# A change to a kernel

A Trainium2 kernel in raw Bass. Each change is traced through the code before it is run; then its result is given, and at the end why.

## The inputs

From the reference program:

~~~python
D_MODEL = 1024
BATCH = 1
SEQ = 512
DEPTH = 2
CTX_LEN = 256
GRID_W = 64
N_BRANCH = 4
BRANCH_WIDTH = 256
RET_HEADS = 4
RET_DK = 64
RET_DV = 64
RET_CHUNK = 128
RET_THETA = 10000.0
GLA_HEADS = 4
GLA_DK = 64
GLA_DV = 64
GLA_RANK = 16
GLA_TAU = 16.0
GLA_CHUNK = 64
GQA_HEADS = 4
GQA_KV_HEADS = 2
GQA_DH = 64
DIFF_HEADS = 4
DIFF_DQK = 32
DIFF_DV = 64
Q_BLOCK = 128
ROPE_THETA = 10000.0
D_FF = 2816
CONV_W = 3
RMS_EPS = 1e-6
IN_WIDTH = sum(w for _, w in IN_SPLITS)
kernel_name = 'hybrid_parallel_ret_gla_gqa_diff_convffn'
_drawn_inputs = setup_inputs
def setup_inputs(seed: int = 0) -> dict:
    key = jax.random.key(seed)
    ks = iter(jax.random.split(key, 32))
    def nrm(shape, s):
        return jax.random.normal(next(ks), shape, jnp.float32) * s
    L = DEPTH
    ret_logit = jnp.log(2.0 ** (5.0 + jnp.arange(RET_HEADS, dtype=jnp.float32)) - 1.0)
    return {
        'x': nrm((BATCH, SEQ, D_MODEL), 1.0),
        'c': nrm((BATCH, D_MODEL), 1.0),
        'ctx': nrm((BATCH, CTX_LEN, D_MODEL), 1.0),
        'c_ctx': nrm((D_MODEL,), 1.0),
        'w_mod': nrm((L, D_MODEL, 6 * D_MODEL), 0.5 * D_MODEL ** -0.5),
        'b_mod': nrm((L, 6 * D_MODEL), 0.02),
        'norm1': 1.0 + nrm((L, D_MODEL), 0.02),
        'norm2': 1.0 + nrm((L, D_MODEL), 0.02),
        'w_in': nrm((L, D_MODEL, IN_WIDTH), D_MODEL ** -0.5),
        'ret_decay': ret_logit[None, None, :] + nrm((L, 2, RET_HEADS), 0.1),
        'gla_gate_up': nrm((L, 2, GLA_RANK, GLA_HEADS * GLA_DK), GLA_RANK ** -0.5),
        'gla_gate_b': nrm((L, 2, GLA_HEADS * GLA_DK), 0.1),
        'gla_norm': 1.0 + nrm((L, GLA_DV), 0.02),
        'gqa_qnorm': 1.0 + nrm((L, GQA_DH), 0.02),
        'gqa_knorm': 1.0 + nrm((L, GQA_DH), 0.02),
        'dif_qnorm': 1.0 + nrm((L, DIFF_DQK), 0.02),
        'dif_knorm': 1.0 + nrm((L, DIFF_DQK), 0.02),
        'dif_lambda': nrm((L, 4, DIFF_DQK), 0.1),
        'dif_subln': 1.0 + nrm((L, DIFF_DV), 0.02),
        'w_branch': nrm((L, N_BRANCH, BRANCH_WIDTH, D_MODEL), BRANCH_WIDTH ** -0.5),
        'w_out': nrm((L, D_MODEL, D_MODEL), D_MODEL ** -0.5),
        'w_up': nrm((L, D_MODEL, 2 * D_FF), D_MODEL ** -0.5),
        'conv_w': nrm((L, CONV_W, D_FF), CONV_W ** -0.5),
        'conv_b': nrm((L, D_FF), 0.02),
        'w_down': nrm((L, D_FF, D_MODEL), D_FF ** -0.5),
    }
def setup_inputs(seed=0):
    import zlib
    import numpy as np
    out = dict(_drawn_inputs(seed))
    spreads = {}
    factors = {'norm1': 6.057,
     'norm2': 6.457,
     'gla_gate_b': 7.786,
     'gla_norm': 8.0,
     'gqa_qnorm': 8.0,
     'gqa_knorm': 8.0,
     'dif_qnorm': 8.0,
     'dif_knorm': 8.0,
     'dif_lambda': 8.0,
     'dif_subln': 8.0,
     'conv_b': 8.0}
    for name, (base, spread) in spreads.items():
        noise = np.random.default_rng([zlib.crc32(name.encode()), seed]).standard_normal(out[name].shape)
        drawn = base * np.exp(spread * noise) if base else spread * noise
        out[name] = jnp.asarray(drawn.astype(out[name].dtype))
    for name, factor in factors.items():
        out[name] = (out[name] * factor).astype(out[name].dtype)
    return out
~~~

## The kernel

This version passes the check below. Parts that the changes do not touch are left out, as marked.

~~~python
import itertools
import math
from contextlib import ExitStack
import numpy as np
import concourse.bass as bass
import concourse.mybir as mybir
from concourse.alu_op_type import AluOpType as ALU
F32 = mybir.dt.float32
F32R = mybir.dt.float32r
U8 = mybir.dt.uint8
ACT = mybir.ActivationFunctionType
AX = mybir.AxisListType.X
P = 128
D = 1024
KT = D // P
LAT, CTX = 512, 256
T = LAT + CTX
# ... lines 18 to 23 left out
MODT = 6 * D // P
# ... lines 25 to 66 left out
    ret = rot(np.arange(LAT, dtype=f)[:, None] * freqs, 64)
# ... lines 68 to 84 left out
class Marks:
    def __init__(self):
        self.known, self.at = {}, {}
    def again(self):
        self.known, self.at, self.value = self.at, {}, {}
    def note(self, sem, keys, by):
        self.value[sem] = self.value.get(sem, 0) + by
        for key in keys:
# ... lines 93 to 96 left out
def segs(w):
    return [(0, min(w, LAT))] + ([(LAT, w)] if w > LAT else [])
# ... lines 99 to 109 left out
def slices_behind(l, b, slot):
    groups = columns_between(l)[b]
    return [("msl", l, groups[slot // 2], 2 * (slot % 2) + n) for n in range(2)] if slot // 2 < len(groups) else []
# ... lines 113 to 121 left out
def gate_parts(l, tiles):
    parts = [(g, s, j, WHOLE) for g in tiles for s in range(len(segs(W[l]))) for j in range(2)]
# ... lines 124 to 126 left out
    return gate_tiles(l)[b][:2] if l > 0 and b == "ret" else []
# ... lines 128 to 133 left out
def gate_plan(l, b, steps):
    parts = gate_parts(l, gate_tiles(l)[b][0 if b == "after" else len(opening_tiles(l, b)):])
# ... lines 136 to 138 left out
        parts = [(g, s, j, of) for g, s, j, _ in parts for of in ((BEGUN, ENDED) if s == 0 else (WHOLE,))]
    plan = [[] for _ in range(steps)]
    for n, part in enumerate(parts):
        plan[n * steps // len(parts)].append(part)
# ... lines 143 to 155 stand in the diff
            order += [("g", l, g) for g in gate_tiles(l)[b] if g not in opening_tiles(l, b)]
        order += [("g", l, g) for g in gate_tiles(l)["after"]]
        order += [("wb", l, u) for u in range(KT)]
        order += [("out", l, u) for u in range(KT)]
# ... lines 160 to 172 left out
def is_split(key):
    return key[0] not in ("mod", "msl", "slice", "dctx", "oraw")
def bass_hybrid_backbone(nc, A, out, marks):
    marks.again()
    chunks = weight_chunks()
# ... lines 178 to 181 left out
    with ctx:
        def sb(name, shape, dt=F32):
            return ctx.enter_context(nc.sbuf_tensor(name, shape, dt))
        xT = sb("xT", [P, KT, T])
        hh_at = nc.sbuf_base
        hh = sb("hh", [P, KT, T], F32R)
        hl = sb("hl", [P, KT, T], F32R)
# ... lines 189 to 192 left out
        AREA = (FT + 2) * T
        arena = sb("arena", [P, AREA])
# ... lines 195 to 204 left out
        modv = sb("modv", [P, MODT, 2])
# ... lines 206 to 213 left out
        S = {}
# ... lines 215 to 218 left out
        def at(key):
            name, n = marks.of(key)
            return semaphore(name), n
        def up(name, *keys, by=1):
            marks.note(name, keys, by)
            return semaphore(name), by
# ... lines 225 to 238 left out
        a1 = tiny[:, 64:96].rearrange("p (w k s) -> p w k s", w=2, k=KT)
# ... lines 240 to 249 left out
        def cut(*sizes):
            o, res = scratch0, []
            for s in sizes:
                res.append(arena[:, o:o + s])
# ... lines 254 to 256 left out
        xin = arena[:, 0:6 * D].rearrange("p (t d) -> p t d", t=NT)
        mask_in = arena[:, 6 * D:6 * D + len(LEVELS) * P]
        rows = arena[:, 10 * T + 2 * D:10 * T + 2 * D + 512].rearrange("p (i n) -> p i n", n=P)
        lams = arena[:, 6 * D + len(LEVELS) * P:6 * D + len(LEVELS) * P + DEPTH * 4 * 32]
        sqb = {1: arena[:, FT * T:(FT + 2) * T].rearrange("p (b t) -> p b t", b=2),
               2: arena[:, 0:2 * T].rearrange("p (b t) -> p b t", b=2)}
        LAST_FF = FT * CTX
        sq_late = arena[:, LAST_FF:LAST_FF + 2 * CTX].rearrange("p (b t) -> p b t", b=2)
        def squares_of(l, which, part):
# ... lines 266 to 269 left out
                return sq_late[:, 0], sq_late[:, 1]
            return arena[:, 5 * T:5 * T + CTX], arena[:, 5 * T + CTX:5 * T + 2 * CTX]
        root_at = {(1, 1): arena[:, AREA - T:AREA], (0, 2): arena[:, 2 * T:3 * T], (1, 2): arena[:, 2 * T:3 * T]}
        tb_at = {key: arena[:, o:o + 2 * T].rearrange("p (b t) -> p b t", b=2)
# ... lines 274 to 280 stand in the diff
        tb = arena[:, 3 * T:5 * T].rearrange("p (b t) -> p b t", b=2)
        o_flat, prep_flat = cut(6 * 256, 2 * T)
        o_sb = o_flat.rearrange("p (t c) -> p t c", c=256)
        prep = prep_flat.rearrange("p (b t) -> p b t", b=2)
        logit_out = arena[:, AREA - T:AREA]
        sel = tiny[:, 240:242]
        def columns_out(g):
            return arena[:, 10 * T + 512 * g:10 * T + 512 * (g + 1)] if g < 4 else logit_out[:, 0:512]
# ... lines 289 to 300 left out
        G = {}
# ... lines 302 to 396 left out
        def psum(key, w=1024):
# ... lines 398 to 400 left out
        def _(pe):
            tenant, used, turn, in_third = {}, [0], [0], [None]
            def room(key, *banks):
                old = list(dict.fromkeys(tenant[b] for b in banks if b in tenant))
                for b in banks:
                    tenant[b] = key
# ... lines 407 to 413 stand in the diff
            def product(acc, key, j, hi, lo, x, y, count=KT // 2, first=0, whole=KT, each=None, offset=0):
                wh, wl = w_halves(key, j)
                for k in range(count):
                    n = first + k
                    if each:
                        pe.wait_ge(*at(each(n)))
# ... lines 420 to 427 stand in the diff
                for s, n in room(key, *banks):
                    pe.wait_ge(s, n)
                acc = psum(key)
                ends = segs(width)
                for j in range(2):
                    for x, y in ends:
                        if x == 0:
                            pe.wait_ge(*at(("split", key, j)))
                        mm = product(acc[:, x:y], key, j, hi, lo, x, y, first=KT // 2 * j,
                                     each=each if each and (x == 0) == (each(0)[3] != "second") else None)
# ... lines 438 to 441 left out
            def token_part(l, b, pair, j, t):
                keys, tiles = [("t", l, b, n) for n in pair], NQ[l] if pair[0] >= 2 else NT
                if (j, t) == (0, 0):
# ... lines 445 to 447 left out
                    third = tenant.get(first + 2)
# ... lines 449 to 474 left out
            def rank_projection(l, banks):
# ... lines 476 to 480 left out
                for j in range(2):
                    pe.wait_ge(*at(("split", key, j)))
                    both = w_halves(key, j)[0]
                    for x, y in segs(T):
                        for k in range(KT // 2):
                            n = KT // 2 * j + k
                            pe.matmul(acc[:, x:y], both[:, k], hh[:, n, x:y], start=n == 0, stop=False)
                            mm = pe.matmul(acc[:, x:y], both[:, k], hl[:, n, x:y], start=False, stop=n == KT - 1)
                    mm.then_inc(*up("pe_half", ("half", key, j), *([("full", key)] if j else [])))
            def gate_logits(l, g):
# ... lines 491 to 497 left out
                for i in range(2):
                    t, rank = 2 * g + i, slice(64 * i, 64 * i + 64)
                    mm = pe.matmul(psum(key)[:, 512 * i:512 * i + 512], q[rank, 4, t * P:(t + 1) * P], gate_up[rank], start=True, stop=True)
                mm.then_inc(*up("pe_full", ("full", key)))
            def values_turned(l):
                key = ("tt", l, "gqa", 0)
                for s, n in room(key, 4, 5):
                    pe.wait_ge(s, n)
                pe.wait_ge(*at(("free", ("t", l, "gqa", 0))))
                for t in range(NT):
# ... lines 508 to 514 stand in the diff
                bank = modulation_bank(g)
                if kk == 0:
                    for s, n in room(("ms", g), bank):
                        pe.wait_ge(s, n)
                pe.wait_ge(*at(("landed", key)))
                w = raw(key).rearrange("p (k c) n -> p k (c n)", k=2)
                for i in range(2):
                    k = 2 * kk + i
                    mm = pe.matmul(psum(("ms", g))[32 * (k % 4):32 * (k % 4) + 32, 0:512], cs_wide[:, k], w[:, i], start=k < 4, stop=k >= 4)
                mm.then_inc(*up("pe_raw", ("used", key), *([("full", ("ms", g))] if kk == 3 else [])))
            def modulation_turned(g):
                for s, n in room(("mt", g), modulation_bank(g)):
                    pe.wait_ge(s, n)
                pe.wait_ge(*at(("sel",)))
                for m in range(4):
                    mm = pe.matmul(psum(("mt", g))[:, 2 * m:2 * m + 2], columns_out(g)[:, m * P:(m + 1) * P], sel, start=True, stop=True)
                mm.then_inc(*up("pe_full", ("full", ("mt", g))))
            def sum_of_modulation(l, g, *banks):
# ... lines 533 to 535 left out
                pe.wait_ge(*at(("used", ("slice", l, g, KT - 1))))
# ... lines 537 to 663 left out
            def softmax(l, b):
# ... lines 665 to 678 left out
                def scores_in_fours(t, h):
# ... lines 680 to 685 left out
                    for i, (x, y) in enumerate(key_halves(t)):
                        for m, key in enumerate(keys):
                            if i == 0:
                                rows = slice(lo + 32 * m, lo + 32 * m + 32)
                                qq, kk = q[rows, c, t * P:(t + 1) * P], q[rows, 2 + c, x:y]
                            else:
                                rows = slice((lo ^ 64) + 32 * m, (lo ^ 64) + 32 * m + 32)
                                qq, kk = q_swap[rows, c, t * P:(t + 1) * P], k_swap[rows, c, x - T // 2:y - T // 2]
# ... lines 694 to 763 left out
            def gla(l, turned):
# ... lines 765 to 816 left out
                def level_pair(t, i):
# ... lines 818 to 822 left out
                    for m, key in enumerate(pair):
# ... lines 824 to 828 left out
                        for h in range(4):
                            pb = 64 * (h % 2)
                            lo = 512 * (h % 2) + P * (h // 2)
                            kk = G["kl"][n % 4][pb:pb + 64, h // 2] if n else q[pb:pb + 64, 2 + h // 2, ts]
# ... lines 833 to 875 left out
            def turn_tokens(kind, k):
                key, first = (kind, k), 4 + 2 * (k % 2)
                for s, n in room(key, first, first + 1):
                    pe.wait_ge(s, n)
                acc = psum(key)
                src = xin if kind == "x" else x_scaled
                for t in range(NT):
                    if k == 0:
                        pe.wait_ge(*at((kind + "_in", t)))
                    mm = pe.transpose(acc[:, t * P:(t + 1) * P], src[:, t, k * P:(k + 1) * P], ident)
                mm.then_inc(*up("pe_full", ("full", key)))
# ... lines 887 to 892 left out
            pe.wait_ge(semaphore("rows_in"), 16 * N_ROWS)
            vectors_turned(1)
            vectors_turned(0)
# ... lines 896 to 914 stand in the diff
                def behind(b, slot):
                    for key in slices_behind(l, b, slot):
                        modulation_slices(key)
# ... lines 918 to 926 left out
                for b in ORDER:
                    nf, nt = len(BR[b]["feat"]), len(BR[b]["tok"])
                    lag = 4 if b == "ret" else 2
                    for j in range(nf + lag):
                        slot = j if j < nf else nf + (j - nf) // 2 if j < nf + nt and (j - nf) % 2 == 0 else None
                        if j < nf:
                            each = None
                            if b == "ret" and j == 0:
                                each = lambda k: ("hl", l, 1, "first", k) if l else ("hl", l, 1, k)
                            if b == "ret" and j == BR[b]["nq"] and l > 0:
                                each = lambda k: ("hl", l, 1, "second", k)
# ... lines 938 to 1021 left out
                for j, key in itertools.product(range(2), pair):
                    pe.wait_ge(*at(("split", key, j)))
                    product(psum(key)[:, 0:y], key, j, mh, ml, 0, y, first=KT // 2 * j,
                            each=(lambda k: ("ml", l, 0, k)) if key == pair[0] else None).then_inc(
# ... lines 1026 to 1028 left out
                for u in range(KT):
# ... lines 1030 to 1036 left out
                    mm.then_inc(*up("pe_raw", ("used", key), ("full", key)))
# ... lines 1038 to 1049 left out
                for j in range(2):
                    for k in range(KT // 2):
                        for key in pair:
                            mm = product(psum(key)[:, y:z], key, j, hh, hl, y, z, count=1, first=KT // 2 * j + k, offset=k,
                                         each=lambda k: ("hl", l, 2, "second", k))
# ... lines 1055 to 1089 left out
                if l + 1 < DEPTH:
                    for u in range(KT):
# ... lines 1092 to 1094 left out
                        for c in range(3):
# ... lines 1096 to 1101 left out
                            mm.then_inc(*up("pe_raw", ("used", key), *([("full", acc_key)] if c == 2 else [])))
# ... lines 1103 to 1118 left out
        def _(sp):
# ... lines 1120 to 1131 left out
            def source(key):
# ... lines 1133 to 1135 left out
                if kind == "msl":
                    g, kk = key[2:]
# ... lines 1138 to 1152 left out
            def store_logits(key):
                l, g = key[1:]
                w = W[l]
                sp.wait_ge(*at(("free", ("g", l, g, len(segs(w)) - 1))))
                sp.dma_start(logits[l, g, :, 0:w], logit_out[:, 0:w]).then_inc(*up("stored", ("stored", l, g), by=16))
            def stream_back(l, k):
                sp.wait_ge(*at(("ysplit", l, k)))
                sp.dma_start(xT[:, k, 0:W[l]], x_kept[l, :, k * T:k * T + W[l]]).then_inc(*up(f"x_back{k}", ("x_back", l, k), by=16))
# ... lines 1161 to 1163 left out
            for n, key in enumerate(chunks):
                l = key[1]
                if n >= RING:
                    before = chunks[n - RING]
                    sp.wait_ge(*at(("split", before, 1) if is_split(before) else ("used", before)))
                if key == ("g", l, gate_tiles(l)["dif"][4]):
                    sp.wait_ge(*at(("turned", l, "dif", feature_order("dif")[-1])))
                    for rows, other in ((slice(0, 64), slice(64, 128)), (slice(64, 128), slice(0, 64))):
# ... lines 1172 to 1175 left out
                dst = raw(key).rearrange("p (k c) n -> p k (c n)", k=2) if key[0] == "msl" else raw(key)[:, 0:src.shape[1]]
                sp.dma_start(dst, src).then_inc(*up(f"landed{n % RING}", ("landed", key), by=16))
                if n >= LATE and chunks[n - LATE][0] == "g" and not (key[0] == "wb" and key[2] > AHEAD):
                    store_logits(chunks[n - LATE])
# ... lines 1180 to 1186 stand in the diff
                if key in KEEP:
                    for k in range(KT):
                        sp.wait_ge(*at(("free", ("x", k)) if l == 0 else ("free", ("dctx", 0, k))))
                    sp.dma_start(x_kept[l], xT[:].rearrange("p k t -> p (k t)")).then_inc(*up("x_kept", ("x_kept", l), by=16))
# ... lines 1191 to 1201 left out
                if chunks[n - AHEAD][0] == "wb":
                    u = chunks[n - AHEAD][2]
# ... lines 1204 to 1218 left out
        def _(pool):
# ... lines 1220 to 1225 left out
            def split(*keys):
                for j, key in itertools.product(range(2), keys):
# ... lines 1228 to 1233 left out
                    if key[0] == "f" and BR[key[2]]["feat"][key[3]] == RANKS:
# ... lines 1235 to 1240 left out
                        pool.tensor_tensor(rest, w, high.bitcast(F32), ALU.subtract).then_inc(*up("w_split", ("split", key, j)))
# ... lines 1242 to 1248 left out
                    pool.tensor_tensor(wl[:, 0:count], w, wh[:, 0:count].bitcast(F32), ALU.subtract).then_inc(
# ... lines 1250 to 1259 left out
            def rest_of_sum(l, u):
                w = PARTS[l, 2]["first"][1]
                pool.wait_ge(*at(("mh", l, u)))
                pool.tensor_tensor(ml[:, u, 0:w], m_sum[:, u % 2, 0:w], mh[:, u, 0:w].bitcast(F32), ALU.subtract).then_inc(
# ... lines 1264 to 1302 left out
        def _(act):
# ... lines 1304 to 1310 left out
            def tokens_out(kind, dst, k):
                act.wait_ge(*at(("full", (kind, k))))
                act.activation(dst[:, k], psum((kind, k))[:, 0:T], ACT.Copy).then_inc(*up("act_free", ("free", (kind, k))))
# ... lines 1314 to 1328 left out
            act.activation(token_root, token_root, ACT.Sqrt, scale=1.0 / D, bias=eps).then_inc(*up("token_roots", ("token_roots",)))
            def decays():
                act.wait_ge(*at(("decays",)))
                act.activation(pp1, pp1, ACT.Exp).then_inc(*up("act_set", ("pp1",)))
                act.activation(lamt, lamt, ACT.Exp).then_inc(*up("act_set", ("lam",)))
                act.wait_ge(*at(("pp1",)))
                act.activation(pp1, pp1, ACT.Ln, bias=1.0).then_inc(*up("act_set", ("softplus",)))
            def strip_exponentials(l, h):
# ... lines 1337 to 1341 left out
                act.activation(e2, dist[:, 0:FAR], ACT.Exp, scale=neg_lg[:, c1:c1 + 1],
                               bias=lg_lat[:, c1:c1 + 1]).then_inc(*up("strip_exps", ("strip_exp", l, h)))
            def norm_of(l, which, part, between={}):
# ... lines 1345 to 1347 left out
                act.activation(rs[:, x:y], psum(key)[:, 0:y - x], ACT.Sqrt, bias=eps).then_inc(*up("act_free", ("free", key)))
                for k in range(KT):
                    act.wait_ge(*at(("scaled", l, which, part, k)))
                    act.activation(hh[:, k, x:y], tb[:, k % 2, x:y], ACT.Identity,
                                   bias=modv[:, 24 * (which - 1) + k, x // LAT:x // LAT + 1]).then_inc(
                        *up("lead_ready", ("hh", l, which, part, k)))
                    if k in between:
                        features_out(1, between[k])
            def sums_out(l, g):
                act.wait_ge(*at(("full", ("mods", l, g))))
                act.activation(sum_rows, psum(("mods", l, g))[:, 0:512], ACT.Copy, scale=float(D)).then_inc(
                    *up("sums_out", ("sums_out", l, g)))
            def modulation_columns(g):
                act.wait_ge(*at(("full", ("ms", g))))
                if g > 4:
                    act.wait_ge(*at(("full", ("mt", g - 1))))
                act.activation(columns_out(g), psum(("ms", g))[:, 0:512], ACT.Copy).then_inc(*up("act_free", ("free", ("ms", g))))
            def modulation_bias(g):
                act.wait_ge(*at(("full", ("mt", g))))
                for m in range(4):
                    ins = act.activation(modv[:, 4 * g + m], psum(("mt", g))[:, 2 * m:2 * m + 2], ACT.Identity,
# ... lines 1369 to 1401 stand in the diff
                for k in range(KT):
                    act.wait_ge(*at(("scaled", l, which, k)))
                    for s, (x, y) in enumerate(segs(w)):
                        ins = act.activation(hh[:, k, x:y], tb[:, k % 2, x:y], ACT.Identity,
                                             bias=modv[:, 24 * (which - 1) + k, s:s + 1])
                    ins.then_inc(*up("lead_ready", ("hh", l, which, k)))
            def out_of_psum(dst, key, w, scale=1.0):
                act.wait_ge(*at(("full", key)))
                act.activation(dst, psum(key)[0:dst.shape[0], 0:w], ACT.Copy, scale=scale).then_inc(*up("act_free", ("free", key)))
            def keep_logits(l, b, step):
                logits_out(l, gate_plan(l, b, steps_of(l, b))[step])
            def logits_out(l, parts):
                for g, s, j, of in parts:
                    if j == 1 and of != BEGUN:
                        x, y = segs(W[l])[s]
# ... lines 1417 to 1443 left out
            def gate_log(l):
# ... lines 1445 to 1447 left out
                for g in range(NT // 2):
                    act.wait_ge(*at(("exp", l, g)))
                    act.activation(G["la"][g], G["la"][g], ACT.Ln, bias=1.0).then_inc(*up("gla_ln", ("ln", l, g)))
# ... lines 1451 to 1461 left out
            def halves_out(l, b, n, scale):
                for to in range(0, P, 32):
                    src = to ^ 32
                    rows = slice(src, src + 32)
                    ins = act.activation(other_halves(l, b, n)[to:to + 32], psum(("f", l, b, n))[rows, 0:LAT], ACT.Identity,
                                         scale=scale[rows], bias=zero[rows])
# ... lines 1468 to 1490 left out
            def root(l, b, n):
# ... lines 1492 to 1494 left out
                if is_q(b, n):
                    act.activation(query_roots(l, b, n), psum(key)[:, 0:query_roots(l, b, n).shape[1]], ACT.Sqrt, bias=eps).then_inc(
                        *up("act_free", ("free", key)))
                    return
                act.activation(key_roots(n)[:, 0:w], psum(key)[:, 0:w], ACT.Sqrt, bias=eps).then_inc(*up("act_free", ("free", key)))
            def softmax(l, b):
                maps = 2 if b == "dif" else 1
                scale = (32 if b == "dif" else 64) ** -0.5
# ... lines 1503 to 1513 left out
                for n, (t, h) in enumerate(order):
# ... lines 1515 to 1517 left out
                    for m in range(maps):
# ... lines 1519 to 1521 left out
                        scale = query_scale(l, b, t, h, m, 0)
# ... lines 1523 to 1525 left out
                        act.activation(out, scored, ACT.Exp, scale=scale,
                                       bias=nmx[:, c:c + 1],
# ... lines 1528 to 1583 left out
            for l in range(DEPTH):
                if l == 0:
                    norm(l, 1)
                for b in ORDER:
# ... lines 1588 to 1654 left out
                    if b != "gqa":
                        act.wait_ge(*at(("osq", l, b)))
                        act.activation(oss[:, 0:4 * NQ[l]], oss[:, 0:4 * NQ[l]], ACT.Sqrt, scale=1.0 / 64,
                                       bias=eps).then_inc(*up("o_roots", ("oroot", l, b)))
# ... lines 1659 to 1661 left out
                for k in range(KT):
# ... lines 1663 to 1666 left out
                    act.activation(hh[:, k, 0:w], yT[:, k, 0:w], ACT.Copy).then_inc(*up("lead_ready", ("yh", l, k)))
                def lead_of_sum(u):
# ... lines 1669 to 1671 left out
                    act.activation(mh[:, u, 0:y], m_sum[:, u % 2, 0:y], ACT.Copy).then_inc(*up("lead_ready", ("mh", l, u)))
# ... lines 1673 to 1686 left out
                for c in range(FT):
# ... lines 1688 to 1691 left out
                    act.activation(cu, psum(("up", l, 2 * c))[:, 0:w], ACT.Identity, scale=cw[:, FT + c:FT + c + 1],
                                   bias=cb[:, c:c + 1]).then_inc(*up("conv_centre", ("centre", l, c)))
# ... lines 1694 to 1698 left out
                for c in range(FT):
# ... lines 1700 to 1702 left out
                    act.activation(ffh[:, c], ff[:, c, 0:LAT], ACT.Copy).then_inc(*up("lead_ready", ("ffh", l, c)))
# ... lines 1704 to 1715 left out
        def _(dve):
# ... lines 1717 to 1727 left out
            def tokens_out(kind, dst, k):
                dve.wait_ge(*at(("full", (kind, k))))
                dve.tensor_copy(dst[:, k], psum((kind, k))[:, 0:T]).then_inc(*up("dve_free", ("free", (kind, k))))
# ... lines 1731 to 1738 left out
            link(dve.tensor_tensor(sel, ident[:, 0:2], ident[:, 32:34], ALU.add))
            link(dve.tensor_tensor(sel, sel, ident[:, 64:66], ALU.add))
            dve.tensor_tensor(sel, sel, ident[:, 96:98], ALU.add).then_inc(*up("sel_set", ("sel",)))
# ... lines 1742 to 1744 left out
            dve.tensor_reduce(lamt, lv[:, :, 0], AX, ALU.add).then_inc(*up("decays", ("decays",)))
# ... lines 1746 to 1749 left out
            def decays_and_lambdas():
                dve.wait_ge(*at(("softplus",)))
                link(dve.scalar_tensor_tensor(out=lg, in0=decay[:], scalar=0.0, in1=pp1, op0=ALU.min, op1=ALU.subtract))
                for cols, factor in ((neg_lg, -1.0), (lg_ctx, float(CTX)), (lg_lat, float(LAT))):
                    link(dve.tensor_scalar(cols, lg, factor, None, ALU.mult))
                for l in range(DEPTH):
                    init = 0.8 - 0.6 * math.exp(-0.3 * l)
# ... lines 1757 to 1763 stand in the diff
                    vectors_out(3)
                    dve.wait_ge(*at(("mask_in",)))
                    link(dve.tensor_copy(mask[:].rearrange("p l t -> p (l t)"), mask_in))
                if k == 5:
                    decays_and_lambdas()
            def modulation_scale(which):
                g = 6 * which - 4
                for half_of_it in (g, g + 1):
                    dve.wait_ge(*at(("free", ("mt", half_of_it))))
                nv = vec[:, 0, VA_N1 + KT * (which - 1):VA_N1 + KT * which].unsqueeze(2).to_broadcast([P, KT, 2])
                step(dve.scalar_tensor_tensor(out=a1[:, which - 1], in0=modv[:, 4 * g:4 * g + KT], scalar=1.0, in1=nv,
                                              op0=ALU.add, op1=ALU.mult), "scale_set", ("scale_set", which))
            def modulation_step(l, g, k):
# ... lines 1777 to 1780 left out
                dve.wait_ge(*at(("landed", ("slice", l, g, k))))
                w = raw(("slice", l, g, k)).rearrange("p k n -> p (k n)")
                if k > 0:
                    dve.wait_ge(*at(("used", ("slice", l, g, k - 1))))
# ... lines 1785 to 1790 left out
                ins.then_inc(*up("mod_slices", ("used", ("slice", l, g, k))))
# ... lines 1792 to 1805 left out
            def norm_of(l, which, part):
# ... lines 1807 to 1813 left out
                def rest(k):
                    dve.wait_ge(*at(("hh", l, which, part, k)))
                    dve.scalar_tensor_tensor(out=hl[:, k, x:y], in0=tb[:, k % 2, x:y], scalar=modv[:, 24 * (which - 1) + k, s:s + 1],
                                             in1=hh[:, k, x:y].bitcast(F32), op0=ALU.add, op1=ALU.subtract).then_inc(
                        *up("rest_ready", ("hl", l, which, part, k)))
                for k in range(KT):
                    if k >= 2:
                        dve.wait_ge(*at(("hl", l, which, part, k - 2)))
# ... lines 1822 to 1827 left out
            def residual_of(l, which, part, u):
# ... lines 1829 to 1836 left out
                step(dve.scalar_tensor_tensor(out=xT[:, u, x:y], in0=psum(key)[:, 0:y - x],
                                              scalar=modv[:, gate + u, x // LAT:x // LAT + 1],
                                              in1=xT[:, u, x:y], op0=ALU.mult, op1=ALU.add), "dve_free", ("free", key))
                total, square = squares_of(l, which, part)
                ins = dve.tensor_tensor(square if u else total, xT[:, u, x:y], xT[:, u, x:y], ALU.mult)
                if u:
                    link(ins)
                    ins = dve.tensor_tensor(total, total, square, ALU.add)
                if u < KT - 1:
                    link(ins)
                else:
                    ins.then_inc(*up("squares", ("sq", l, which, part)))
# ... lines 1849 to 1870 stand in the diff
                        dve.wait_ge(*at(("squ", l, which, k - 2)))
                    step(dve.tensor_tensor(sqb[which][:, k % 2, 0:w], xT[:, k, 0:w], xT[:, k, 0:w], ALU.mult),
                         "squares", ("sq", l, which, k))
                if which == 1 and l > 0:
# ... lines 1875 to 1877 left out
                if l == 0:
                    modulation_scale(which)
                def rest(k):
                    dve.wait_ge(*at(("hh", l, which, k)))
                    for s, (x, y) in enumerate(segs(w)):
                        ins = dve.scalar_tensor_tensor(out=hl[:, k, x:y], in0=tb[:, k % 2, x:y],
                                                       scalar=modv[:, 24 * (which - 1) + k, s:s + 1],
                                                       in1=hh[:, k, x:y].bitcast(F32), op0=ALU.add, op1=ALU.subtract)
                    ins.then_inc(*up("rest_ready", ("hl", l, which, k)))
                for k in range(KT):
                    if k >= 2:
                        dve.wait_ge(*at(("hl", l, which, k - 2)))
                    for s, (x, y) in enumerate(segs(w)):
# ... lines 1891 to 1893 left out
                    ins.then_inc(*up("scaled", ("scaled", l, which, k)))
# ... lines 1895 to 2003 left out
            def softmax(l, b):
                maps = 2 if b == "dif" else 1
                scale = (32 if b == "dif" else 64) ** -0.5
# ... lines 2007 to 2020 left out
                def normalised(t):
# ... lines 2022 to 2029 left out
                    if b == "dif":
# ... lines 2031 to 2034 left out
                        dve.tensor_reduce(oss[:, 4 * t:4 * t + 4], sq4, AX, ALU.add).then_inc(
                            *up("o_squares", ("osq", l, b) if t == NQ[l] - 1 else ("osq", l, b, t)))
                        link(dve.tensor_tensor(o4, o4, onorm[:, 1, l].unsqueeze(1).to_broadcast([P, 4, 64]), ALU.mult))
                def differ(n):
# ... lines 2039 to 2046 left out
                    dve.scalar_tensor_tensor(out=prob[:, h % 2, 0, lo:T], in0=prob[:, h % 2, 1, lo:T], scalar=r,
                                             in1=prob[:, h % 2, 0, lo:T], op0=ALU.mult, op1=ALU.add).then_inc(
# ... lines 2049 to 2089 left out
            def gla(l):
# ... lines 2091 to 2101 left out
                for g in range(NT // 2):
                    dve.wait_ge(*at(("ln", l, g)))
                    dve.scalar_tensor_tensor(out=G["la"][g], in0=G["lx"][g], scalar=0.0, in1=G["la"][g], op0=ALU.min,
                                             op1=ALU.subtract).then_inc(*up("gla_la", ("la", l, g)))
# ... lines 2106 to 2133 left out
                            ins = dve.scalar_tensor_tensor(out=G["S"][:, nxt, c], in0=G["S"][:, cur, c],
                                                           scalar=el[:, c, cur:cur + 1], in1=G["U"][:, cur, c],
                                                           op0=ALU.mult, op1=ALU.add)
# ... lines 2137 to 2178 left out
            def finish(l, b):
# ... lines 2180 to 2193 left out
                dve.tensor_reduce(oss[:, 0:4 * nq], sq4, AX, ALU.add).then_inc(*up("o_squares", ("osq", l, b)))
# ... lines 2195 to 2216 left out
            for l in range(DEPTH):
# ... lines 2218 to 2231 left out
                for k in range(KT):
                    dve.wait_ge(*at(("yh", l, k)))
                    dve.tensor_tensor(hl[:, k, 0:w], yT[:, k, 0:w], hh[:, k, 0:w].bitcast(F32), ALU.subtract).then_inc(
                        *up("rest_ready", ("ysplit", l, k)))
                def rest_of_sum(u):
                    y = PARTS[l, 2]["first"][1]
                    dve.wait_ge(*at(("mh", l, u)))
                    dve.tensor_tensor(ml[:, u, 0:y], m_sum[:, u % 2, 0:y], mh[:, u, 0:y].bitcast(F32), ALU.subtract).then_inc(
# ... lines 2240 to 2257 left out
                if l == 0:
                    dve.wait_ge(*at(("free", ("mt", 11))))
# ... lines 2260 to 2263 left out
                def rest_of_wide(c):
                    dve.wait_ge(*at(("ffh", l, c)))
                    dve.tensor_tensor(ffl[:, c, 0:LAT], ff[:, c, 0:LAT], ffh[:, c].bitcast(F32), ALU.subtract).then_inc(
# ... lines 2267 to 2333 left out
~~~

## The check

Each version is built for the chip and then run in the instruction-level simulator with its race detector on. The run must end, and the outputs must be finite and agree with the reference within bounds. A version can fail by a data race, a semaphore race, a deadlock, NaN or inf, wrong values, a read of memory that it has not written, or a refusal by the build. The simulator fills memory that was never written with NaN and refuses most reads of bytes that still belong to an earlier tile.

## Change 1, to the kernel above

~~~diff
--- before.py
+++ after.py
@@ -143,13 +143,17 @@
     return plan
 def steps_of(l, b):
     return {"ret": 4, "gla": 8, "gqa": 4, "dif": 4}[b] * NQ[l] if b != "after" else 1
+OPENING = (2, 3, 0, 1)
+FIRST = ("f", 0, "ret", 0)
 def weight_chunks():
     order = []
     for l in range(DEPTH):
-        order += [("msl", l, g, kk) for g in range(4) for kk in range(4) if l == 0]
+        for g in OPENING if l == 0 else ():
+            order += [FIRST] if g == OPENING[-1] else []
+            order += [("msl", l, g, kk) for kk in range(4)]
         for b in ORDER:
             for j, n in enumerate(feature_order(b)):
-                order += [("f", l, b, n)] + slices_behind(l, b, j)
+                order += [key for key in [("f", l, b, n)] if key != FIRST] + slices_behind(l, b, j)
                 order += [("g", l, g) for g in opening_tiles(l, b) if j == BR[b]["nq"] - 1]
             for pair in token_pairs(b):
                 order += [("t", l, b, n) for n in pair] + slices_behind(l, b, len(BR[b]["feat"]) + pair[0] // 2)
@@ -274,7 +278,6 @@
                  for key, o in (((1, 1), 10 * T + 128), ((0, 2), 3 * T), ((1, 2), 3 * T))}
         x_scaled = arena[:, 16 * T:24 * T].rearrange("p (t d) -> p t d", t=NT)
         xn = xT
-        tb_first = arena[:, 16 * T:18 * T].rearrange("p (b t) -> p b t", b=2)
         unread = arena[:, 10 * T:10 * T + 2 * D].rearrange("p (b d) -> p b d", b=2)
         token_root = oss[:, 0:NT]
         rs = arena[:, 2 * T:3 * T]
@@ -407,7 +410,9 @@
                 base[key] = 512 * banks[0]
                 return [at(("free", k)) for k in old]
             def next_chunk(key):
-                while chunks[used[0]][0] == "slice":
+                if key == FIRST:
+                    return
+                while chunks[used[0]][0] == "slice" or chunks[used[0]] == FIRST:
                     used[0] += 1
                 assert chunks[used[0]] == key, (key, chunks[used[0]])
                 used[0] += 1
@@ -420,8 +425,10 @@
                     pe.matmul(acc, wh[:, offset + k], hi[:, n, x:y], start=n == 0, stop=False)
                     pe.matmul(acc, wh[:, offset + k], lo[:, n, x:y], start=False, stop=False)
                     mm = pe.matmul(acc, wl[:, offset + k], hi[:, n, x:y], start=False, stop=n == whole - 1)
-                    if each and key == ("f", 0, "ret", 0):
+                    if each and key == FIRST:
                         turn_tokens("x", n)
+                        if n == 0:
+                            modulation_turned(OPENING[-1])
                 return mm
             def projection(key, hi, lo, width, banks, each=None):
                 next_chunk(key)
@@ -508,7 +515,7 @@
                     mm = pe.transpose(psum(key)[:, t * P:(t + 1) * P], q[:, 4, t * P:(t + 1) * P], ident)
                 mm.then_inc(*up("pe_full", ("full", key)))
             def modulation_bank(g):
-                return g if g < 4 else 6 if g in (5, 7) else 7
+                return OPENING.index(g) if g < 4 else 6 if g in (5, 7) else 7
             def modulation_slices(key):
                 l, g, kk = key[1:]
                 next_chunk(key)
@@ -896,19 +903,21 @@
             pe.wait_ge(*at(("cs",)))
             for l in range(DEPTH):
                 if l == 0:
-                    for g in range(4):
+                    tiles_behind = {(0, 3): (0,), (1, 1): (1, 2), (1, 3): (3,), (2, 1): (4, 5), (2, 3): (6, 7)}
+                    for i, g in enumerate(OPENING):
                         for kk in range(4):
                             modulation_slices(("msl", l, g, kk))
-                            if kk % 2 == 1:
-                                turn_tokens("xn", 2 * g + kk // 2)
-                        if g == 0:
+                            for k in tiles_behind.get((i, kk), ()):
+                                turn_tokens("xn", k)
+                            if (i, kk) in ((1, 1), (2, 1)):
+                                modulation_turned(OPENING[i - 1])
+                        if i == 0:
                             pe.wait_ge(semaphore("consts"), 16 * N_CONST)
                             pe.wait_ge(semaphore("vectors_in"), 16 * (len(loads) - N_HW))
                             vectors_turned(2)
                             vectors_turned(3)
-                        if g > 0:
-                            modulation_turned(g - 1)
-                    modulation_turned(3)
+                        if i == 2:
+                            modulation_turned(g)
                 def turned(b, slot):
                     if slot % 2 == 0 and 0 < slot // 2 <= len(columns_between(l)[b]):
                         modulation_turned(columns_between(l)[b][slot // 2 - 1])
@@ -1180,7 +1189,7 @@
                 if key == ("wb", l, AHEAD):
                     for late in chunks[n - LATE + 1:n - AHEAD]:
                         store_logits(late)
-                if key == ("f", 0, "ret", 0):
+                if key == ("f", 0, "ret", 1):
                     sp.dma_start(*loads[2]).then_inc(*up("dist_in", ("dist_in",), by=16))
                 if key == ("f", 0, "ret", 1):
                     sp.dma_start(*loads[1]).then_inc(*up("rope_in", ("rope_in", 0), by=16))
@@ -1369,33 +1378,39 @@
                                          bias=vec[:, 0, VA_BMOD + 4 * g + m:VA_BMOD + 4 * g + m + 1])
                 ins.then_inc(*up("act_free", ("free", ("mt", g))))
             def tokens_again(k):
-                act.wait_ge(*at(("scaled", 0, 1, k)))
-                act.wait_ge(*at(("hh", 0, 1, k)))
+                act.wait_ge(*at(("hl", 0, 1, k)))
                 tokens_out("x", xT, k)
             def norm(l, which):
                 w = W[l] if which == 2 else T
                 key = ("norm", l, which)
                 if l == 0 and which == 1:
+                    def lead_of(k):
+                        act.wait_ge(*at(("scaled", l, which, k)))
+                        for s, (x, y) in enumerate(segs(w)):
+                            ins = act.activation(hh[:, k, x:y], xn[:, k, x:y], ACT.Identity, bias=modv[:, k, s:s + 1])
+                        ins.then_inc(*up("lead_ready", ("hh", l, which, k)))
+                    scale, more_scale, shift, more_shift = OPENING
                     tokens_out("xn", xn, 0)
                     act.wait_ge(*at(("free", ("vec", 0))))
-                    for g in range(4):
-                        modulation_columns(g)
-                        if g == 1:
-                            decays()
-                        if g < 3:
-                            tokens_out("xn", xn, 2 * g + 2)
-                        if g > 0:
-                            modulation_bias(g - 1)
-                    modulation_bias(3)
-                    act.wait_ge(*at(("scale_set", 1)))
-                    for k in range(KT):
-                        for s, (x, y) in enumerate(segs(w)):
-                            ins = act.activation(hh[:, k, x:y], xn[:, k, x:y], ACT.Identity, scale=a1[:, 0, k, s:s + 1],
-                                                 bias=modv[:, k, s:s + 1])
-                        ins.then_inc(*up("lead_ready", ("hh", l, which, k)))
-                        if k >= 1:
-                            tokens_again(k - 1)
-                    tokens_again(KT - 1)
+                    modulation_columns(scale)
+                    tokens_out("xn", xn, 2)
+                    modulation_bias(scale)
+                    decays()
+                    modulation_columns(more_scale)
+                    tokens_out("xn", xn, 4)
+                    modulation_bias(more_scale)
+                    modulation_columns(shift)
+                    tokens_out("xn", xn, 6)
+                    modulation_bias(shift)
+                    for k in range(KT // 2):
+                        lead_of(k)
+                    modulation_columns(more_shift)
+                    modulation_bias(more_shift)
+                    tokens_again(0)
+                    lead_of(4)
+                    for k in range(5, KT):
+                        lead_of(k)
+                        tokens_again(2 * k - 8)
                     return
                 act.wait_ge(*at(("full", key)))
                 act.activation(rs[:, 0:w], psum(key)[:, 0:w], ACT.Sqrt, bias=eps).then_inc(*up("act_free", ("free", key)))
@@ -1757,7 +1772,7 @@
                     link(dve.tensor_tensor(neg_lam[:, l:l + 1], lamt[:, 2 * l + 1:2 * l + 2], lamt[:, 2 * l:2 * l + 1], ALU.subtract))
                     link(dve.tensor_scalar(neg_lam[:, l:l + 1], neg_lam[:, l:l + 1], -init, None, ALU.add))
                     link(dve.tensor_scalar(onorm[:, 1, l], onorm[:, 1, l], 1.0 - init, None, ALU.mult))
-            for k in range(1, KT, 2):
+            for k in range(1, KT - 1, 2):
                 tokens_out("xn", xn, k)
                 if k == 1:
                     vectors_out(2)
@@ -1849,22 +1864,33 @@
             def norm(l, which):
                 w = W[l] if which == 2 else T
                 if l == 0 and which == 1:
-                    modulation_scale(1)
-                    for k in (KT - 2, KT - 1):
+                    def scaled(k):
                         dve.wait_ge(*at(("free", ("xn", k))))
+                        for s, (x, y) in enumerate(segs(w)):
+                            ins = dve.tensor_scalar(xn[:, k, x:y], xn[:, k, x:y], a1[:, 0, k, s:s + 1], None, ALU.mult)
+                        ins.then_inc(*up("scaled", ("scaled", l, which, k)))
                     def rest_of(k):
                         dve.wait_ge(*at(("hh", l, which, k)))
-                        dve.tensor_tensor(hl[:, k], tb_first[:, k % 2], hh[:, k].bitcast(F32), ALU.subtract).then_inc(
-                            *up("rest_ready", ("hl", l, which, k)))
-                    for k in range(KT):
-                        if k >= 2:
-                            dve.wait_ge(*at(("hl", l, which, k - 2)))
                         for s, (x, y) in enumerate(segs(w)):
-                            ins = dve.tensor_scalar(tb_first[:, k % 2, x:y], xn[:, k, x:y], a1[:, 0, k, s:s + 1], modv[:, k, s:s + 1],
-                                                    ALU.mult, ALU.add)
-                        ins.then_inc(*up("scaled", ("scaled", l, which, k)))
-                        dve.wait_ge(*at(("scaled", l, which, k)))
+                            ins = dve.scalar_tensor_tensor(out=hl[:, k, x:y], in0=xn[:, k, x:y], scalar=modv[:, k, s:s + 1],
+                                                           in1=hh[:, k, x:y].bitcast(F32), op0=ALU.add, op1=ALU.subtract)
+                        ins.then_inc(*up("rest_ready", ("hl", l, which, k)))
+                    def tokens_again(k):
+                        dve.wait_ge(*at(("hl", l, which, k)))
+                        tokens_out("x", xT, k)
+                    modulation_scale(1)
+                    for k in range(5):
+                        scaled(k)
+                    tokens_out("xn", xn, KT - 1)
+                    for k in range(5, KT):
+                        scaled(k)
+                    for k in range(KT // 2):
                         rest_of(k)
+                    tokens_again(1)
+                    rest_of(4)
+                    for k in range(5, KT):
+                        rest_of(k)
+                        tokens_again(2 * k - 7)
                     return
                 for k in (range(KT) if l > 0 or which == 2 else ()):
                     if k >= 2:
~~~

### Trace

1. Hunks in order.
 - `weight_chunks`: msl groups in order 2, 3, 0, 1, with `FIRST` before group 1; the chunks at indices 0..16 are permuted.
 - `tb_first` (arena 16T..18T) is removed.
 - `next_chunk` skips `FIRST`.
 - `product` adds `modulation_turned(1)` after n = 0 (bank 3).
 - `modulation_bank`: groups 2, 3, 0, 1 take banks 0, 1, 2, 3.
 - PE opening loop: new places for `xn` turns (banks 4-7) and modulation turns.
 - SP: the `dist_in` load moves to `("f", 0, "ret", 1)`.
 - ACT `norm`: `lead_of` from scaled xn, new order, half of `tokens_again`.
 - DVE start loop stops before k = 7.
 - DVE `norm`: in-place scaling of xn, new `rest_of`, odd `tokens_again`.

2. Chunk order. The list begins msl 2 (n = 0..3), msl 3 (4..7), msl 0 (8..11), FIRST (12), msl 1 (13..16). PE calls `next_chunk` for msl 0, reaching used = 12. For `("msl", 0, 1, 0)` the loop skips index 12 and asserts index 13, which matches. `projection(FIRST)` returns without moving, and the entry at 17 comes next. From 17 onward every index is unchanged, so `n % RING` and the `n - AHEAD` tests are the same. A count error closes here. `raw` and `w_halves` are left out.

3. PE order by hand: msl 2, xn 0, vectors 2 and 3; msl 3 kk 0-1, xn 1, xn 2, mt 2, kk 2-3, xn 3; msl 0 kk 0-1, xn 4, xn 5, mt 3, kk 2-3, xn 6, xn 7, mt 0; msl 1; then FIRST. ACT order: xn 0, columns 2, xn 2, bias 2, decays, columns 3, xn 4, bias 3, columns 0, xn 6, bias 0, leads 0-3, columns 1, bias 1, x 0, lead 4, then lead 5, x 2, lead 6, x 4, lead 7, x 6. DVE: xn 1, 3, 5, scale, scaled 0-4, xn 7, scaled 5-7, rests 0-3, x 1, rest 4, then rest 5, x 3, rest 6, x 5, rest 7, x 7.

4. Is there a cycle? mt 2 needs columns 2, issued after xn 0 only. `xn` 4 takes banks 4, 5 and needs xn 2 freed, which ACT does before bias 2. mt 3 needs columns 3, before xn 4 on ACT. xn 6 needs xn 4 freed; xn 7 needs xn 5 freed by DVE. mt 0 needs columns 0, before xn 6 on ACT. `decays` waits on DVE's early reduce; DVE's `softplus` wait at k = 5 needs ACT only as far as `decays`. All advance.

5. Does the inner loop of FIRST close? n = 0 needs hl 0, from rest 0, from lead 0, from scaled 0 (mt 2, mt 3 and xn 0 freed). x 0 then takes banks 4, 5 after xn 6 is freed. mt 1 needs columns 1, which follows lead 3 on ACT. n = 2 needs x 0 freed, after bias 1, whose mt 1 was issued at n = 0. n = 3 needs x 1 freed, after rest 3. n = 4 needs hl 4, from lead 4 after x 0, and x 2 freed, which follows lead 5. n = 7 needs hl 7 and x 5 freed, which follows rest 6. No cycle. FIRST's own banks are in left-out lines; banks 0 and 1 would hold mt 2 and mt 3, already freed.

6. SBUF reuse. `xn = xT`. `scaled(k)` waits `("free", ("xn", k))`, whichever engine copied k. `rest_of(k)` reads xn k after hh k, and ACT's lead waited for scaled k, so DVE's own write has landed. `tokens_again` on both engines waits `("hl", 0, 1, k)`, which follows both readers of xn k, before xT k is overwritten. These close. In place, `tensor_scalar` has identical input and output patterns; fp32 SBUF operands with a [P, 1] scalar are legal, as is the `scalar_tensor_tensor` form already used for `hl`.

7. Now `modv`. `lead_of` has `bias=modv[:, k, s:s + 1]`. Who writes it? `modulation_bias(g)` on ACT: `act.activation(modv[:, 4 * g + m], ...)`, signalled by `up("act_free", ("free", ("mt", g)))`. So modv 0..3 come from bias 0, and modv 4..7 from bias 1, both on ACT, the engine that then reads them. Does any wait stand between bias 0 and lead 0 that implies bias 0 completed? The printed sequence is `modulation_bias(shift)` then `lead_of(0)`, whose only wait is `act.wait_ge(*at(("scaled", l, which, k)))`.

8. What does scaled 0 imply? DVE waits in `modulation_scale(1)` with g = 2: `("free", ("mt", 2))` and `("free", ("mt", 3))`; then `("free", ("xn", 0))`. On ACT these precede columns 0, xn 6 and bias 0. DVE's earlier waits, xn 1, 3, 5 and `softplus` among them, are also earlier. So scaled 0 can be reached with bias 0 not yet started or still in flight. The same holds for scaled 1, 2 and 3, and the wait on full mt 0 inside bias 0 comes before its writes.

9. Does the before version have the cover? It issued all four biases as groups 0, 1, 2, 3 and then `act.wait_ge(*at(("scale_set", 1)))`, which implies free mt 3, an increment after bias 0 and bias 1 in the same in-order stream. With group 2 and 3 first, that cover has turned round: it now comes before the shift biases. The removed wait has no replacement for mt 0.

10. Is queue order enough? ScalarE's queue is strict FIFO, but the Trainium skill's VectorE page says its drain does not make a same-engine read-after-write safe, and reports a ScalarE accumulator output read stale as the next op's `scale` operand. It also reports that one intervening DVE op removed the stale read; here three activations (m = 1, 2, 3) stand between the write of modv 0 and lead 0, so the hardware values might survive. The kernel treats such order as insufficient: `act.wait_ge(*at(("pp1",)))` separates Exp and Ln on the same columns, and the old `tokens_again` waited for ACT's own `hh` k although hh k + 1 lay between. A race detector that needs a semaphore flags lead 0.

11. The second case: bias 1, then `tokens_again(0)` waits hl 0 and full x 0, and lead 4 waits scaled 4. PE issues x 0 before mt 1, hl 0 precedes bias 1, and scaled 4 predates it too. Modv 4 is equally unordered with lead 4.

12. DVE's `rest_of` reads modv k after hh k, a later ACT increment in the same FIFO, so that reader is behind the writes. `dist_in` moves later on SP, which delays its readers; those lines are left out. The bank change keeps ms g and mt g in one bank, with `room` waiting for the copy.

13. Weighing: no cycle, no bank conflict and no missing writer turned up. What stands is the ACT read of `modv` right after ACT's own write with no semaphore between, on every schedule, first at lead 0 and again at lead 4. A data race report is the forecast; the remaining doubt is whether the detector accepts in-order ACT execution at that distance.

Verdict before the run: it fails with a data race (chance of passing: 17 in 100).

### Result

The version failed with a data race.

~~~text
RaceCondition: Single-core race (core 0)
READ(modv) without proper synchronization with prior op WRITE(modv) which is Activation instruction #60, but this READ is only synchronized with Activation instructions through #58.
Prior Instruction I-19509 : ACT Activation wait:S[pe_full]>=15 out=[dt.float32@modv_set:[[96, 128], [1, 2]]] in=[dt.float32@ps_set+1024:[[4096, 128], [1, 2]], dt.float32@vec_set:[[512, 128], [1, 1]], 1, 0] func=ActivationFunctionType.Identity 
Current Instruction I-19514 : ACT Activation wait:S[scaled]>=1 out=[dt.float32r@hh_set:[[6144, 128], [1, 512]]] in=[dt.float32@xT_set:[[6144, 128], [1, 512]], dt.float32@modv_set:[[96, 128], [1, 1]], 1, 0] func=ActivationFunctionType.Identity 
~~~

## Trying a fix

Steps 7 to 9 found it: #60 writes `modv` from `ps_set+1024`, bank 2, group 0's m = 0; lead 0 waits only `S[scaled]>=1`, which covers ACT through #58. Lead 4 needs the same cover for group 1, as step 11 says. A repair waits on each shift bias's own increment.

~~~diff
--- before.py
+++ after.py
@@ -1403,4 +1403,5 @@
                     tokens_out("xn", xn, 6)
                     modulation_bias(shift)
+                    act.wait_ge(*at(("free", ("mt", shift))))
                     for k in range(KT // 2):
                         lead_of(k)
@@ -1408,4 +1409,5 @@
                     modulation_bias(more_shift)
                     tokens_again(0)
+                    act.wait_ge(*at(("free", ("mt", more_shift))))
                     lead_of(4)
                     for k in range(5, KT):
~~~

Each increment sits on the last of four bias activations, so its count covers all of a group's `modv` writes before leads 0 and 4; DVE's `rest_of` inherits the cover through `hh`. Both waits name earlier ACT increments, so no cycle arises and no count changes. The risk is a second fault hidden behind the first, likely a reader in a left-out line that relied on ACT freeing every `x` tile or on the old `dist_in` place. Chance of passing: 84 in 100.

The patched version passed the check.

The run confirms that the two waits are enough for the check; the patched version was not run on a chip. Both cure the missing order rather than quiet the check. The first gives up the overlap of lead 0 with the completion of the bias activations before it. The wait before `lead_of(4)` was not tested alone. One attribution above needs correction: `S[scaled]>=1` reaches ACT only as far as bias 3's last activation, #57 when counted back from #60. The cover through #58, the copy `modulation_columns(shift)`, comes from ACT's earlier wait on full `mt` 0, since PE turns group 0 only after that copy has freed the bank. The forecast's risk about readers of `x` and `dist_in` was a guess at left-out lines, marked as such.

## Why change 1 failed

The rule comes from the message: even on one engine, a read needs a wait that covers the earlier write, or an explicit drain between them. In the first kernel `act.wait_ge(*at(("scale_set", 1)))` gave it, because free `mt` 3 came after free `mt` 0 and 1 on ACT.

Harm on a chip is unclear: three activations separate the pair, and the Trainium skill's VectorE page measures stale same-engine reads only for consecutive operations.

The trace in hindsight. The forecast before the run was right. Steps 7 to 9 decided it. The message settles the doubt in steps 10 and 13: three activations in one queue do not satisfy the detector. Step 11's second place, `modv` 4 at `lead_of(4)`, was not reached by the failing run; the patched version guards it, and no run shows whether the detector would have reported it. Step 2's unchanged indices from 17 on assume that the left-out `feature_order` starts with feature 0. Steps 2, 5 and 12 say which lines were left out.

To carry over. When a reordering moves the producers that one wait covered transitively, recheck each read of what they write, those on the writing engine included: here `scale_set` stopped covering the shift biases once groups 2 and 3 came first.
